# A change to a kernel

A Trainium2 kernel in Tile. Each change is traced through the code before it is run; then its result is given, and at the end why.

## The inputs

From the reference program:

~~~python
D_MODEL = 1024
BATCH = 1
SEQ = 1024
DEPTH = 1
DEC_BATCH = 8
DEC_SEQ = 1
PAST_LEN = 1024
PAGE_SIZE = 128
HEAD_DIM = 64
NSA_HEADS = 8
NSA_KV_HEADS = 2
NSA_REP = NSA_HEADS // NSA_KV_HEADS
CMP_LEN = 32
CMP_STRIDE = 16
SEL_LEN = 64
SEL_TOPK = 16
WINDOW = 512
Q_BLOCK = 128
ROPE_THETA = 10000.0
GDN_HEADS = 4
GDN_DK = 128
GDN_DV = 128
CONV_W = 4
GDN_CHUNK = 64
NSA_Q_W = NSA_HEADS * HEAD_DIM
NSA_KV_W = NSA_KV_HEADS * HEAD_DIM
GDN_QK_W = GDN_HEADS * GDN_DK
GDN_V_W = GDN_HEADS * GDN_DV
GDN_CONV_CH = 2 * GDN_QK_W + GDN_V_W
MIX_W = NSA_Q_W + GDN_V_W
IN_W = NSA_Q_W + 6 * NSA_KV_W + 3 * NSA_HEADS + GDN_CONV_CH + GDN_V_W + 2 * GDN_HEADS
_FF_RAW = -(-8 * D_MODEL // 3)
D_FF = -(-_FF_RAW // 256) * 256
NEG = -1e30
SEL_BONUS = 1e4
EPS = 1e-6
kernel_name = 'hybrid_nsa_gdn_decode_step'
F32 = jnp.float32
_drawn_inputs = setup_inputs
def setup_inputs(seed: int = 0) -> dict:
    key = jax.random.key(seed)
    ks = jax.random.split(key, 20)
    n_pages = PAST_LEN // PAGE_SIZE
    n_pool = DEC_BATCH * n_pages * 5 // 4
    w_buf = min(WINDOW, PAST_LEN)
    G, dh = NSA_KV_HEADS, HEAD_DIM
    nrm = jax.random.normal
    page_table = jax.random.permutation(ks[0], n_pool)[:DEC_BATCH * n_pages].reshape(DEC_BATCH, n_pages).astype(jnp.int32)
    return {
        'x_prompt': nrm(ks[1], (BATCH, SEQ, D_MODEL), F32),
        'x_sample': nrm(ks[2], (DEC_BATCH, DEC_SEQ, D_MODEL), F32),
        'cache_nsa_kv': nrm(ks[3], (DEPTH, n_pool, PAGE_SIZE, 4, G, dh), F32),
        'cache_nsa_win': nrm(ks[4], (DEPTH, DEC_BATCH, w_buf, 2, G, dh), F32),
        'state_gdn_S': 0.1 * nrm(ks[5], (DEPTH, DEC_BATCH, GDN_HEADS, GDN_DK, GDN_DV), F32),
        'state_gdn_conv': nrm(ks[6], (DEPTH, DEC_BATCH, CONV_W - 1, GDN_CONV_CH), F32),
        'page_table': page_table,
        'norm_mix': 1.0 + 0.02 * nrm(ks[7], (DEPTH, D_MODEL), F32),
        'w_in': nrm(ks[8], (DEPTH, D_MODEL, IN_W), F32) * D_MODEL ** -0.5,
        'nsa_cmp_pe': 0.1 * nrm(ks[9], (DEPTH, 2, CMP_LEN, dh), F32),
        'nsa_cmp_w': nrm(ks[10], (DEPTH, 2, CMP_LEN, dh, dh), F32) * (CMP_LEN * dh) ** -0.5,
        'gdn_conv_w': 0.5 * nrm(ks[11], (DEPTH, CONV_W, GDN_CONV_CH), F32),
        'gdn_a_log': jnp.log(jax.random.uniform(ks[12], (DEPTH, GDN_HEADS), F32, 1.0, 16.0)),
        'gdn_dt_bias': jnp.log(jnp.expm1(jax.random.uniform(ks[13], (DEPTH, GDN_HEADS), F32, 0.001, 0.1))),
        'gdn_norm': 1.0 + 0.02 * nrm(ks[14], (DEPTH, GDN_DV), F32),
        'w_out': nrm(ks[15], (DEPTH, MIX_W, D_MODEL), F32) * MIX_W ** -0.5,
        'norm_ffn': 1.0 + 0.02 * nrm(ks[16], (DEPTH, D_MODEL), F32),
        'w_gate_up': nrm(ks[17], (DEPTH, D_MODEL, 2 * D_FF), F32) * D_MODEL ** -0.5,
        'w_down': nrm(ks[18], (DEPTH, D_FF, D_MODEL), F32) * D_FF ** -0.5,
        'norm_final': 1.0 + 0.02 * nrm(ks[19], (D_MODEL,), F32),
    }
def setup_inputs(seed=0):
    import zlib
    import numpy as np
    out = dict(_drawn_inputs(seed))
    spreads = {}
    factors = {'gdn_norm': 6.652, 'norm_ffn': 4.133, 'norm_final': 2.824}
    for name, (base, spread) in spreads.items():
        noise = np.random.default_rng([zlib.crc32(name.encode()), seed]).standard_normal(out[name].shape)
        drawn = base * np.exp(spread * noise) if base else spread * noise
        out[name] = __import__('jax').numpy.asarray(drawn.astype(out[name].dtype))
    for name, factor in factors.items():
        out[name] = (out[name] * factor).astype(out[name].dtype)
    return out
~~~

## The kernel

This version passes the check below. Parts that the changes do not touch are left out, as marked.

~~~python
from contextlib import ExitStack
from itertools import chain
import numpy as np
import concourse.bass as bass
import concourse.tile as tile
from concourse import mybir
from concourse._compat import with_exitstack
F32 = mybir.dt.float32
F32R = mybir.dt.float32r
BF = mybir.dt.bfloat16
I32 = mybir.dt.int32
AF = mybir.ActivationFunctionType
OP = mybir.AluOpType
AX = mybir.AxisListType
D = 1024
T = 1024
NB = 8
NT = T + NB
CH = 344
FF = 2816
EPS = 1e-6
NEG = -1e30
PSUM = bass.MemoryType.PSUM
DRAM = bass.MemoryType.DRAM
ID, ONE, UIN, GSM, C2S, SEL, IDX, GE = 0, 128, 256, 384, 512, 528, 544, 560
BM, SB, MD, MW, MC, CW = 561, 565, 568, 696, 824, 1336
def _constants():
# ... lines 28 to 44 left out
    for b in range(8):
        end = np.arange(64)[None, :] * 16 + 31
        c[:, MC + 64 * b:MC + 64 * b + 64] = np.where(end > 128 * b + i[:, None], NEG, 0.0)
    inv = (10000.0 ** (-np.arange(32) * 2.0 / 64)).astype(np.float32)
    pos = np.minimum(np.arange(NT), T).astype(np.float32)
    ang = (pos[:, None] * inv[None, :]).astype(np.float64)
    co, si = np.cos(ang).astype(np.float32), np.sin(ang).astype(np.float32)
    rope = np.concatenate([co, co, si, -si], axis=1)
# ... lines 53 to 58 stand in the diff
    mm, tr = nc.tensor.matmul, nc.tensor.transpose
    V, S, G = nc.vector, nc.scalar, nc.gpsimd
    ld, send = nc.sync.dma_start, nc.sync.dma_start
    y_p, y_s, kv_p, win_p, S_p, conv_p, kv_s, win_s, S_s, conv_s = O
    xp = A['x_prompt'][0]
    xs = A['x_sample'].rearrange("b t d -> (b t) d")
    w_in = A['w_in'][0]
# ... lines 66 to 70 left out
    def pool(name, bufs=1, side="left", space=None):
        kw = {"space": space} if space is not None else {"side": side}
        return tc.tile_pool(name=name, bufs=bufs, reuse_waits="tile", **kw)
    dram = ctx.enter_context(tc.tile_pool(name="dram", bufs=1, space=DRAM))
    con = ctx.enter_context(pool("con"))
    q_scr = dram.tile([T, 512], F32, name="q_scr")
    w_scr = dram.tile([512, 256], F32, name="w_scr")
    c_scr = dram.tile([12, 128, T], F32, name="c_scr")
    z_scr = dram.tile([4, 128, T], F32, name="z_scr")
    u_scr = dram.tile([128, 32, 128], F32, name="u_scr")
    k_scr = dram.tile([8, 128, 2560], F32, name="k_scr")
    x_scr = dram.tile([2, 128, 32, 32], F32, name="x_scr")
    x2_scr = dram.tile([8, 128, 4, 128], F32, name="x2_scr")
# ... lines 84 to 90 stand in the diff
        tag = ALIAS.get(tag, tag) if tag not in ps_bufs else tag
        if tag == "g":
            return psg.tile([128, 512], F32, name="g", bufs=2)
        return ps_now[0].tile([128, 512], F32, name=tag, bufs=ps_bufs[tag])
    def psum_phase(p, **bufs):
        ps_now[0] = p
        ps_bufs.clear()
        ps_bufs.update(bufs)
    def schedule(*streams):
        clock = 0.0
        live = [[0.0, None, g] for g in streams]
        while live:
# ... lines 103 to 106 left out
            step = next(x[2], live)
# ... lines 108 to 114 left out
    def split(h, l, src):
        S.copy(h, src)
        V.tensor_tensor(l, src, h.bitcast(F32), op=OP.subtract)
    class Stores(list):
        def __init__(self, dma=None):
            self.dma = dma or send
        def flush(self):
            while self:
                self.dma(*self.pop(0))
        def put(self, dst, src):
            self.append((dst, src))
# ... lines 126 to 144 left out
    be = mp.tile([128, 9, 4], F32, name="be")
# ... lines 146 to 158 left out
        for _ in range(3):
# ... lines 160 to 166 left out
        S.activation(e, e, AF.Exp, scale=-1.0)
        s1, z2, r1 = (pool.tile(shape, F32, name=n) for n in ("sp1", "sp2", "spr"))
        V.tensor_scalar(s1, e, 2.0, None, op0=OP.add)
        V.reciprocal(s1, s1)
        V.tensor_tensor(s1, s1, e, op=OP.mult)
        V.tensor_tensor(z2, s1, s1, op=OP.mult)
# ... lines 173 to 175 left out
        V.scalar_tensor_tensor(r1, r1, 1.0, s1, op0=OP.add, op1=OP.mult)
        V.tensor_scalar(e, x, 0.0, None, op0=OP.max)
        V.scalar_tensor_tensor(r1, r1, 2.0, e, op0=OP.mult, op1=OP.add)
# ... lines 179 to 194 left out
        last = pc.tile([128, 12, 11], F32, name="last", bufs=1)
# ... lines 196 to 230 left out
        wh = pc.tile([128, 8, 128], F32R, name="ch_h")
        wl = pc.tile([128, 8, 128], F32R, name="ch_l")
        raw = pc.tile([128, 8, 128], F32, name="ch_raw")
        ld(raw, w_in[:, col:col + 128].rearrange("(k p) c -> p k c", p=128))
        S.copy(wh, raw)
        G.tensor_tensor(wl, raw, wh.bitcast(F32), op=OP.subtract)
# ... lines 237 to 245 left out
        p1 = left.enter_context(pool("p1", 1, "right"))
# ... lines 247 to 281 left out
        anchor, raws = [None], []
# ... lines 283 to 285 left out
                raw = raws[-1].tile([128, 352], F32, name="wraw", bufs=8 if len(raws) == 1 else 5)
# ... lines 287 to 290 left out
                h = pw.tile([128, 352], F32R, name="wh", bufs=10)
                l = pw.tile([128, 352], F32R, name="wl", bufs=10)
# ... lines 293 to 313 left out
                    q8 = pw.tile([128, 352], F32, name="q8", bufs=1)
# ... lines 315 to 378 left out
        first = ExitStack()
# ... lines 380 to 439 left out
        V.tensor_scalar(be, be, 1.0, None, op0=OP.add)
# ... lines 441 to 451 left out
        V.tensor_tensor(kgs, pt, gc, op=OP.subtract)
# ... lines 453 to 455 left out
    HB = [128, 4, 128]
    def sumsq(gw, pv, tag):
        sq = gw.tile(HB, F32, name="sq", bufs=1)
        S.activation(sq, pv, AF.Square)
        ss = gw.tile([128, 4], F32, name=tag + "ss")
        V.tensor_reduce(out=ss, in_=sq, op=OP.add, axis=AX.X)
        V.tensor_scalar(ss, ss, EPS, None, op0=OP.add)
# ... lines 463 to 480 left out
        G.affine_select(out=dc, in_=dc, compare_op=OP.is_ge, fill=0.0, base=0,
                        pattern=[[0, 4], [1, 128]], channel_multiplier=-1)
# ... lines 483 to 499 left out
        X = gw.tile([128, 32, 32], F32, name="X", bufs=1)
# ... lines 501 to 534 left out
            def both(lhs, rhs, then):
                for n in range(2):
                    p = four(lambda o, h: mm(o, lhsT=lhs[n][:, h], rhs=rhs[n][:, h], start=True, stop=True))
                    then(n, p)
# ... lines 539 to 543 left out
            Y, XTn, Xn, Z = tiles("Y"), tiles("XTn"), tiles("Xn"), tiles("Z")
# ... lines 545 to 614 left out
        t0 = slice(128 * c, 128 * c + 128)
# ... lines 616 to 648 left out
        V.tensor_tensor(aq, p, aq, op=OP.mult)
        G.tensor_tensor(qg, q_, qg, op=OP.mult)
# ... lines 651 to 657 left out
        t0 = slice(128 * c, 128 * c + 128)
        p = four(outp, "tp")
        sq = gw.tile(HB, F32, name="sq", bufs=1)
        S.activation(sq, p, AF.Square)
        os_ = gw.tile([128, 4], F32, name="oss")
        V.tensor_reduce(out=os_, in_=sq, op=OP.add, axis=AX.X)
# ... lines 664 to 678 left out
        for src in range(2):
# ... lines 680 to 689 left out
        for src in range(2):
# ... lines 691 to 703 left out
        for src in range(2):
# ... lines 705 to 745 left out
    def mixers(tail):
        with pool("mid") as mid, pool("psb", space=PSUM) as ps:
            psum_phase(ps, S=3, X=2, O=1)
            rest = front()
            ckt_, cvn_, gsc_ = (mid.tile(sh, F32, name=n) for sh, n in
                                (([128, 9, 64], "ckt"), ([64, 9, 128], "cvn"), ([128, 8, 24], "gsc")))
            V.memset(ckt_[:, :, 63], 0.0)
            sv.update(ckt=ckt_, cvn=cvn_, gsc=gsc_)
            cw, cst = compress_setup(mid)
            def attention_main():
                yield lambda: "gdn" in start and "nat2" in start
                with pool("at", 2) as at:
                    with pool("ac", 1) as tmp:
                        yield from compress_prompt(tmp, cw, cst)
                    with pool("as", 1) as tmp:
                        for g in range(2):
                            start["stack", g] = yield from attention_stacks(at, tmp, g)
                    yield lambda: "nat" in start
                    start.update(free=1)
                    with pool("aq", 2) as aq, pool("aw", 2) as aw:
                        start.update(aq=aq, aw=aw)
                        yield lambda: done["P"] == 17
            start, done = {}, dict(Q=0, A=0, F=0, C=0, P=0, W=0)
# ... lines 769 to 775 stand in the diff
            neg = lg.tile([128, 8, 24], F32, name="neg")
            V.tensor_scalar(neg, gab[:, :8, :24], -1.0, None, op0=OP.mult)
            V.tensor_copy(sv['gsc'].rearrange("p i (g b h) -> p i g h b", g=2, b=3),
                          softplus(lg, neg, [128, 8, 24]).rearrange("p i (g h b) -> p i g h b", g=2, b=3))
        yield from gdn_prepare(start)
        yield from gdn_scan(start)
        start.update(gdn=1)
        yield lambda: "free" in start and done["C"] >= 1
        yield from sample_gdn()
        yield from sample_attention(cw, cst)
        hT = start["hT"] = residual_tiles(tail.enter_context(pool("ht", 1, "right")))
        rn = start["rn"] = tail.enter_context(pool("rn", 1, "right")).tile([128, 9], F32, name="rn")
        with pool("rs", 1, "right") as op:
# ... lines 789 to 799 stand in the diff
            yield lambda: "aq" in start and done["A"] >= u - 1 and done["C"] >= u - 3
            q = load_queries(start["aq"], g, i)
# ... lines 802 to 805 left out
    def attention_maxima(start, done):
        for u, (i, g) in enumerate(UNITS):
# ... lines 808 to 871 left out
        t0 = slice(128 * i, 128 * i + 128)
        qn = aw.tile([128, 4, 64], F32, name="qn")
        ld(qn, q_scr[t0, 256 * g:256 * g + 256].rearrange("p (h d) -> p h d", d=64))
        q2 = aw.tile([128, 4, 2, 64], F32R, name="q2")
# ... lines 876 to 889 left out
        w0 = 128 * max(0, i - 4)
        return 128 * (i + 1), w0, 128 * (i + 1) - w0
    def score_maxima(aw, st, q, g, i):
        nk, w0, nw_ = window(i)
# ... lines 894 to 952 left out
        V.tensor_tensor(sm, sm, pw.bitcast(F32), op=OP.mult)
        s1, t1, z2, r1 = (aw.tile(sh, F32, name=n) for n in ("s1", "t1", "z2", "r1"))
        V.tensor_scalar(s1, sm, 1.0, None, op0=OP.add)
# ... lines 956 to 958 left out
        V.tensor_tensor(z2, t1, t1, op=OP.mult)
# ... lines 960 to 966 left out
        V.scalar_tensor_tensor(r1, r1, 1.0, t1, op0=OP.add, op1=OP.mult)
# ... lines 968 to 981 left out
        nk, w0, nw_ = window(i)
# ... lines 983 to 988 left out
        O = bank("O")
# ... lines 990 to 993 left out
        late = []
# ... lines 995 to 1016 left out
        t0 = slice(128 * i, 128 * i + 128)
# ... lines 1018 to 1036 left out
        sq = gw.tile([128, 64], F32, name="sg_sq", bufs=1)
        csf = cs[:, 0:8].rearrange("p m b -> p (m b)")
        V.tensor_tensor(sq, csf, csf, op=OP.mult)
# ... lines 1040 to 1050 left out
        V.tensor_tensor(qk, q_, k_, op=OP.mult)
# ... lines 1052 to 1078 left out
        V.tensor_tensor(vn, vn, bt, op=OP.mult)
        V.tensor_tensor(o, pv[:, :, 0], eg, op=OP.mult)
        V.tensor_tensor(qk, qk, vn, op=OP.mult)
        V.tensor_tensor(o, o, qk, op=OP.add)
# ... lines 1083 to 1097 left out
        sq = gw.tile([128, 32], F32, name="sg_sq2", bufs=1)
        of = o.rearrange("p h b -> p (h b)")
        V.tensor_tensor(sq, of, of, op=OP.mult)
# ... lines 1101 to 1105 left out
        V.tensor_tensor(of, of, ro, op=OP.mult)
        S.activation(zs, zs, AF.Silu)
        V.scalar_tensor_tensor(o, o, nw, zs, op0=OP.mult, op1=OP.mult)
# ... lines 1109 to 1116 left out
        G.iota(io, pattern=[[0, 1]], base=0, channel_multiplier=1)
# ... lines 1118 to 1141 left out
        V.tensor_scalar(gt, gt, 1.0, None, op0=OP.add)
# ... lines 1143 to 1162 left out
                ks = sw.tile([128, 1024], F32, name="ks", bufs=4)
# ... lines 1164 to 1191 left out
                kw = sw.tile([128, 512], F32, name="kw", bufs=4)
# ... lines 1193 to 1310 left out
    CUTS = ((0, 384), (384, 384), (768, 264))
# ... lines 1312 to 1315 left out
        at.tiles, at.pool = H, hp
        return at
    def residual(op, hT):
        for t in range(9):
            n, c0 = (128, 128 * t) if t < 8 else (NB, T)
            raw = op.tile([128, D], F32, name="xraw", bufs=1)
            ld(raw[:n], xp[c0:c0 + n] if t < 8 else xs)
            x = op.tile([128, D], F32R, name="xr", bufs=1)
            ld(x[:n].bitcast(F32), raw[:n])
            for k4 in range(2):
                p = bank("g")
                pv = p.rearrange("p (k t) -> p k t", k=4)
                for k in range(4):
                    kk = 4 * k4 + k
# ... lines 1330 to 1349 stand in the diff
            out.append((k, h, l))
        return out
# ... lines 1352 to 1358 stand in the diff
        keep = Stores()
        for m in range(8):
            wh, wl = w.pop(0)
            p = bank("g")
            for i, (k, mh, ml) in enumerate(mix):
                for j, (x, y) in enumerate(((wh, mh), (wh, ml), (wl, mh))):
                    mm(p[:, :n], lhsT=x[:, k], rhs=y[:, :n], start=i == 0 and j == 0, stop=i == 7 and j == 2)
                if i % 2 and i < 7:
                    yield 0.96, OGAP
            V.tensor_tensor(hT(m, t0), hT(m, t0), p[:, :n], op=OP.add)
# ... lines 1369 to 1377 stand in the diff
        a0, n0 = CUTS[c]
# ... lines 1379 to 1388 stand in the diff
        v = op.tile([128, 3], F32, name="vo", bufs=1)
        V.memset(v, 1.0)
# ... lines 1391 to 1411 stand in the diff
        def parts(n, src):
            t = B[n]
            for k in (slice(0, 2), slice(2, 4)):
                S.copy(t[0][:, k], src[:, k])
                (G if k.start else V).tensor_tensor(t[1][:, k], src[:, k], t[0][:, k].bitcast(F32), op=OP.subtract)
                yield
        def sub(out, x, y):
# ... lines 1419 to 1434 stand in the diff
    W_GU = A['w_gate_up'][0]
    count = {"raw": 0, "si": 0}
    def ring(gw, kind, first, shape, dtype=F32):
        n = count[kind]
        count[kind] += 1
        return gw.tile(shape, dtype, name=f"q{first + n % 3}")
    def gu_raw(gw, k2, cols, slot=None):
        raw = gw.tile([128, 4, 256], F32, name=f"q{slot}") if slot else ring(gw, "raw", 7, [128, 4, 256])
        n = 256 // len(cols)
        for x, o in enumerate(cols):
            i = ld(raw[:, :, n * x:n * x + n], W_GU[512 * k2:512 * k2 + 512, o:o + n].rearrange("(k p) c -> p k c", p=128))
        return raw, i
    def wsplit(dst, src, eng=None):
# ... lines 1448 to 1479 stand in the diff
        for k2 in range(2):
            raw, i = gu_raw(gw, k2, (o,))
            r.append(raw)
        if u % 2 and u // 2 < NB:
            with tc.issue_after(i.ins):
                ld(win_s[u // 2, 0:511], win_c[u // 2, 1:512])
        return r
    WS, WL = (V, V), (V, G)
    def both(x, y):
        for _ in zip(x, y):
            yield
        yield from y
    def run(plan, n):
        for x in range(n):
# ... lines 1494 to 1524 stand in the diff
            tag, b = ORDER[n]
            new = (tag, q) not in banks
            if new:
                banks[tag, q] = bank(tag)
            p = banks[tag, q][:, :258]
            bh, bl = B[b]
            for k in range(nk):
                c = slice(128 * k, 128 * k + 128)
                for j, (x, y) in enumerate(((0, bh), (0, bl), (1, bh))):
                    mm(p, lhsT=w[n][:, x, c], rhs=y[:, k, 258 * q:258 * q + 258], start=new and k == 0 and j == 0,
                       stop=k == nk - 1 and j == 2, skip_group_check=True)
            yield q, n, p
            next(prep, None)
    SERIAL = [(q, n) for q in range(2) for n in range(7)]
    PAIRED = [(q, n) for n in range(7) for q in range(2)]
    def gate_pair(gw, B, w, prep):
        out = []
        for q, n, p in pair_products(B, w, 4, prep, SERIAL):
            if n == 0:
                si = ring(gw, "si", 10, [128, 4, 258])
# ... lines 1545 to 1561 left out
    def up_pair(tw, B, w, prep, sis, j, keep):
        for q, n, p in pair_products(B, w, 4, prep, SERIAL):
            si = sis[q]
# ... lines 1565 to 1587 left out
    def combo(pools, b, x, shape, dtype=F32R):
        name = SLOT[b]
        return pools[name[0] == "T"].tile(shape, dtype, name=name + "hl"[x])
    def group_raw(gw, g):
        r = [gw.tile([128, NT], F32, name=f"q{x}") for x in range(4)]
        for x in range(4):
            ld(r[x], g_scr[1 + 4 * g + x])
        return r
    POOLED = ()
    def group_build(pools, r, g, C, spare=None):
        n1, n2 = slice(0, HN), slice(HN, NT)
        plan = {}
        def loc(x, t):
            return [r[x + k][:, t] for k in range(2)]
        b11, b12, b21, b22 = loc(0, n1), loc(0, n2), loc(2, n1), loc(2, n2)
        def part(step, b, src):
            def hi():
                c = combo(pools, b, g % 2, [128, 2, 2, HN])
                C[b] = c[:, 0], c[:, 1]
                for k in range(2):
                    S.copy(c[:, 0, k], src[k])
            def lo():
                for k in range(2):
                    (G if k and b in POOLED and g else V).tensor_tensor(
                        C[b][1][:, k], src[k], C[b][0][:, k].bitcast(F32), op=OP.subtract)
            plan.setdefault(step, []).append(hi)
            plan.setdefault(step + (1 if spare is not None else 3), []).append(lo)
        def sub(step, o, a, b, eng=G):
            def f():
                for k in range(2):
                    eng.tensor_tensor(o[k], a[k], b[k], op=OP.subtract)
            plan.setdefault(step, []).append(f)
        if spare is not None:
            t1 = [spare[:, k] for k in range(2)]
            sub(1, t1, b12, b11)
            sub(3, b12, b22, b12)
            part(7, (0, 0), b11)
            part(8, "T3", b12)
            sub(8, b11, b22, t1, V)
            part(9, "T2", b11)
            part(10, (1, 0), b21)
            sub(11, b21, b21, b11)
            part(11, "T1", t1)
# ... lines 1631 to 1648 stand in the diff
        g, m = v // 4, v % 4
        ld(raw, A['w_down'][0, 128 + 512 * g:640 + 512 * g, 256 * m:256 * m + 256].rearrange("(k p) c -> p k c", p=128))
# ... lines 1651 to 1666 stand in the diff
        ld(gf, _ap(A['norm_final'], 0, [[0, 128], [1, D]]))
        for x, j in enumerate((0, 21)):
            for dst, b, src in ((gs, ((0, 0), "T3")[x], g_scr[j]),
                                (wd, ("T2", (1, 0))[x], A['w_down'][0, 128 * j:128 * j + 128])):
                n = src.shape[-1]
                raw = gw.tile([128, n], F32, name=f"q{2 * x + (dst is wd)}")
                ld(raw, src)
                t = combo(pools, b, 1, [128, 2, n])
                S.copy(t[:, 0], raw)
                G.tensor_tensor(t[:, 1], raw, t[:, 0].bitcast(F32), op=OP.subtract)
                dst.append((t[:, 0], t[:, 1]))
                yield
        yield gs, wd, gf
    def last_down(fw, pools, acc, gs, wd, gf):
        for t in (8, 0, 1, 2, 3, 4, 5, 6, 7):
            c0 = 128 * t if t < 8 else NT - 128
            y = combo(pools, ("T4", (1, 1))[t % 2], 1, [128, D], F32)
            p = ps_now[0].tile([128, 1024], F32, name="Y", bufs=3)
            for hf in range(2):
# ... lines 1686 to 1690 left out
                for m in range(4 * hf, 4 * hf + 4):
                    mm(p[:, 128 * m:128 * m + 128], lhsT=acc(m, slice(c0, c0 + 128)), rhs=ident, start=False,
                       stop=m == 4 * hf + 3)
            ss = fw.tile([128, 1], F32, name="yss", bufs=2)
            S.activation(y, p, AF.Square, accum_out=ss)
            V.tensor_scalar(ss, ss, 1.0 / D, EPS, op0=OP.mult, op1=OP.add)
            rs = rsqrt(fw, ss, [128, 1], "y")
            V.scalar_tensor_tensor(y, p, rs, gf, op0=OP.mult, op1=OP.mult)
            if t < 8:
                ld(y_p[0, c0:c0 + 128], y)
# ... lines 1701 to 1743 stand in the diff
            keep = Stores()
            raws = pair_raw(gw, 1)
            C = [{} for _ in range(5)]
            for u in range(20):
                if u < 19:
                    w_next, a = unit_weights(gw, hT.pool, u + 1, raws)
                    prep = pair_weights(w_next, *a)
                    if u < 18:
                        raws = pair_raw(gw, u + 2)
                else:
                    gr = group_raw(gw, 0)
                    w_next = down_tiles(gw, tw, 0)
                    a = [down_raw(gw, v) for v in range(2)]
                    spare = gw.tile([128, 2, HN], F32, name="q11")
                    prep = both(pair_weights(w_next, *a[0]), group_build(pools, gr, 0, C[0], spare))
                if u % 2 == 0:
                    sis = gate_pair(gw, B, w, prep)
                else:
                    up_pair(tw, B, w, prep, sis, 1 + u // 2 * 2, keep)
                for _ in prep:
# ... lines 1764 to 1802 stand in the diff
            last_down(gw, pools, acc, *[x for x in last if x][0])
_INS = ['x_prompt', 'x_sample', 'cache_nsa_kv', 'cache_nsa_win', 'state_gdn_S', 'state_gdn_conv', 'page_table',
        'norm_mix', 'w_in', 'nsa_cmp_pe', 'nsa_cmp_w', 'gdn_conv_w', 'gdn_a_log', 'gdn_dt_bias', 'gdn_norm',
        'w_out', 'norm_ffn', 'w_gate_up', 'w_down', 'norm_final']
_OUTS = [(1, 1024, 1024), (8, 1, 1024), (1, 1, 1024, 4, 2, 64), (1, 1, 512, 2, 2, 64), (1, 1, 4, 128, 128),
         (1, 1, 3, 1536), (1, 8, 1, 4, 2, 64), (1, 8, 512, 2, 2, 64), (1, 8, 4, 128, 128), (1, 8, 3, 1536)]
def kernel(**inputs):
    import concourse.bacc as _bacc
    from concourse.bass_utils import run_bass_kernel_spmd as _run
    nc = _bacc.Bacc("TRN2", target_bir_lowering=False, num_devices=1)
    arrays, args = {}, {}
# ... lines 1814 to 1816 left out
    for name, a in data.items():
        arrays[f"in_{name}_dram"] = a
        args[name] = nc.dram_tensor(f"in_{name}_dram", a.shape, mybir.dt.from_np(a.dtype), kind="ExternalInput").ap()
# ... lines 1820 to 1824 left out
~~~

## The check

Each version is built for the chip and then run in the instruction-level simulator with its race detector on. The run must end, and the outputs must be finite and agree with the reference within bounds. A version can fail by a data race, a semaphore race, a deadlock, NaN or inf, wrong values, a read of memory that it has not written, or a refusal by the build. The simulator fills memory that was never written with NaN and refuses most reads of bytes that still belong to an earlier tile. Tile gives a tile its slot at its first write; tiles of one tag take their slots in the order in which the code first writes them, while other ready work may be reordered; a deadlock over slots is found when the kernel is built.

## Change 1, to the kernel above

~~~diff
--- before.py
+++ after.py
@@ -53,6 +53,16 @@
     return c, rope
 def _ap(a, off, pat):
     return bass.AP(tensor=a.tensor, offset=a.offset + off, ap=[list(p) for p in pat])
+class InOrder:
+    def __init__(self, tc, engine):
+        self.tc, self.engine = tc, engine
+    def __getattr__(self, name):
+        op = getattr(self.engine, name)
+        def issue(*args, **kw):
+            i = op(*args, **kw)
+            self.tc.keep_in_program_order(i)
+            return i
+        return issue
 @with_exitstack
 def hybrid_step(ctx, tc, A, O, phases=9, mix=None):
     nc = tc.nc
@@ -84,7 +94,8 @@
     h_scr = dram.tile([8, 128, NT], F32, name="h_scr")
     g_scr = dram.tile([22, 128, NT], F32, name="g_scr")
     m_scr = dram.tile([D, NT], F32, name="m_scr") if mix is None else mix
-    psg = ctx.enter_context(tc.tile_pool(name="psg", bufs=2, space=PSUM))
+    psg_stack = ctx.enter_context(ExitStack())
+    psg = psg_stack.enter_context(tc.tile_pool(name="psg", bufs=2, space=PSUM))
     ps_now, ps_bufs = [None], {}
     ALIAS = {"mm": "X", "tp": "S", "gd": "g"}
     def bank(tag="mm"):
@@ -769,7 +780,7 @@
             schedule(rest(start), attention_main(), small_streams(cw, cst, start, done, tail), attention_post(start, done),
                      attention_queries(start, done), attention_offsets(start, done), attention_maxima(start, done),
                      attention_values(start, done))
-        return start["hT"], start["rn"], start["oq"], start["op"]
+        return start["hT"], start["rn"], start["oq"], start["op"], start["last"]
     def small_streams(cw, cst, start, done, tail):
         yield lambda: "k" in start
         with pool("lg", 1, "left") as lg:
@@ -789,11 +800,13 @@
             yield from residual(op, hT)
         op = start["op"] = tail.enter_context(ExitStack())
         op = start["oq"] = start["op"].enter_context(pool("oq", 1, "right"))
-        for c in range(3):
+        for c in range(2):
             last = max(u for u, (i, g) in enumerate(UNITS) if i < 3 * c + 3)
             yield from out_proj(op, hT, c, lambda: done["W"] > last)
-            if c < 2:
-                norm_stats(op, hT, rn, c)
+            for _ in norm_stats(op, hT, rn, c):
+                pass
+        start["last"] = ([out_weights(op, m) for m in range(2)], out_mix(op, 2, (4, 5, 6, 7)),
+                         [out_raw(op, m) for m in (2, 3)])
     UNITS = [(i, g) for i in (2,1,0,5,4,3,7,6) for g in range(2)]
     def attention_queries(start, done):
         for u, (i, g) in enumerate(UNITS):
@@ -1330,20 +1343,30 @@
                     tr(pv[:, k, :n].bitcast(F32R), x[:n, 128 * kk:128 * kk + 128], identr[:n, :n])
                 S.copy(hT.tiles[k4][:, :, c0:c0 + n], pv[:, :, :n])
                 yield 0.25, 0.5
-    def out_weights(op, c, m):
-        raw = op.tile([128, 8, 128], F32, name="woraw", bufs=2)
+    def out_raw(op, m, gw=None, slot=None):
+        raw = gw.tile([128, 8, 128], F32, name=f"q{slot}") if slot else op.tile([128, 8, 128], F32, name="woraw", bufs=2)
         ld(raw, A['w_out'][0, :, 128 * m:128 * m + 128].rearrange("(k p) c -> p k c", p=128))
-        wh = op.tile([128, 8, 128], F32R, name="woh", bufs=2)
-        wl = op.tile([128, 8, 128], F32R, name="wol", bufs=2)
+        return raw
+    def out_weights(op, m, raw=None, gw=None, slots=None, eng=None):
+        raw = out_raw(op, m) if raw is None else raw
+        if slots:
+            wh, wl = (gw.tile([128, 8, 128], F32R, name=f"q{x}") for x in slots)
+        else:
+            wh = op.tile([128, 8, 128], F32R, name="woh", bufs=2)
+            wl = op.tile([128, 8, 128], F32R, name="wol", bufs=2)
         S.copy(wh, raw)
-        (G if c < 2 else V).tensor_tensor(wl, raw, wh.bitcast(F32), op=OP.subtract)
+        (eng or G).tensor_tensor(wl, raw, wh.bitcast(F32), op=OP.subtract)
         return wh, wl
+    def mix_raw(op, c, k, name="mraw"):
+        a, n = CUTS[c]
+        raw = op.tile([128, 384], F32, name=name, bufs=2)
+        ld(raw[:, :n], m_scr[128 * k:128 * k + 128, a:a + n])
+        return raw
     def out_mix(op, c, ks):
-        a, n = CUTS[c]
+        n = CUTS[c][1]
         out = []
         for k in ks:
-            raw = op.tile([128, 384], F32, name="mraw", bufs=2)
-            ld(raw[:, :n], m_scr[128 * k:128 * k + 128, a:a + n])
+            raw = mix_raw(op, c, k)
             h = op.tile([128, 384], F32R, name="mh", bufs=8)
             l = op.tile([128, 384], F32R, name="ml", bufs=8)
             split(h[:, :n], l[:, :n], raw[:, :n])
@@ -1352,7 +1375,7 @@
     def out_proj(op, hT, c, ready):
         a, n = CUTS[c]
         t0 = slice(a, a + n)
-        w = [out_weights(op, c, m) for m in range(2)]
+        w = [out_weights(op, m) for m in range(2)]
         mix = out_mix(op, c, (4, 5, 6, 7))
         yield ready
         mix += out_mix(op, c, (0, 1, 2, 3))
@@ -1369,9 +1392,14 @@
             keep.flush()
             keep.put(h_scr[m][:, t0], hT(m, t0))
             if m < 6:
-                w.append(out_weights(op, c, m + 2))
+                w.append(out_weights(op, m + 2))
             yield 0.96, OGAP
         keep.flush()
+    def out_part(p, w, mix, ks, n):
+        for i in ks:
+            k, mh, ml = mix[i]
+            for j, (x, y) in enumerate(((0, mh), (0, ml), (1, mh))):
+                mm(p, lhsT=w[x][:, k], rhs=y[:, :n], start=i == 0 and j == 0, stop=i == 7 and j == 2)
     def pieces(c):
         return [(x, a, min(128, CUTS[c][1] - a)) for x, a in enumerate(range(0, CUTS[c][1], 128))]
     def norm_stats(op, hT, r, c):
@@ -1379,10 +1407,16 @@
         t0 = slice(a0, a0 + n0)
         acc = op.tile([128, 384], F32, name="sqo", bufs=2)
         S.activation(acc[:, :n0], hT(0, t0), AF.Square)
-        for m in range(1, 8):
-            sq = op.tile([128, 384], F32, name="mraw", bufs=2)
-            S.activation(sq[:, :n0], hT(m, t0), AF.Square)
-            (V if m % 2 or c == 2 else G).tensor_tensor(acc[:, :n0], acc[:, :n0], sq[:, :n0], op=OP.add)
+        yield
+        sq = []
+        for m in range(1, 9):
+            if m < 8:
+                sq.append(op.tile([128, 384], F32, name="mraw", bufs=2))
+                S.activation(sq[-1][:, :n0], hT(m, t0), AF.Square)
+            if m > 1:
+                (V if m % 2 == 0 or c == 2 else G).tensor_tensor(acc[:, :n0], acc[:, :n0], sq[m - 2][:, :n0], op=OP.add)
+            if m < 8:
+                yield
         p = bank("g")
         for x, a, n in pieces(c):
             mm(p[:n, x:x + 1], lhsT=acc[:, a:a + n], rhs=ones[:, 0:1], start=True, stop=True)
@@ -1391,21 +1425,29 @@
         for x, a, n in pieces(c):
             V.tensor_scalar(v[:n, x:x + 1], p[:n, x:x + 1], 1.0 / D, EPS, op0=OP.mult, op1=OP.add)
         V.tensor_copy(r[:, 3 * c:3 * c + 3], rsqrt(op, v, [128, 3], "f"))
+        yield
     HN = NT // 2
     def norm_ffn(op, hT, r, B, gff, c):
         a0, n0 = CUTS[c]
-        p = ps_now[0].tile([128, 1024], F32, name="Y", bufs=2)
+        p = bank("Y")
         for x, a, n in pieces(c):
             mm(p[:, a:a + n], lhsT=bc(r[:n, 3 * c + x:3 * c + x + 1], 128), rhs=ident[:n, :n], start=True, stop=True)
-        for m in range(8):
-            h = hT(m, slice(a0, a0 + n0))
-            V.scalar_tensor_tensor(h, h, gff[:, m:m + 1], p[:, :n0], op0=OP.mult, op1=OP.mult)
-            for nh in range(2):
-                a, b = max(a0, HN * nh), min(a0 + n0, HN * nh + HN)
-                if a < b:
-                    hi, lo = (t[:, m % 4, a - HN * nh:b - HN * nh] for t in B[m // 4, nh])
-                    S.copy(hi, hT(m, slice(a, b)))
-                    (G if m % 2 else V).tensor_tensor(lo, hT(m, slice(a, b)), hi.bitcast(F32), op=OP.subtract)
+        yield
+        low = []
+        for m in range(9):
+            late, low = low, []
+            if m < 8:
+                h = hT(m, slice(a0, a0 + n0))
+                V.scalar_tensor_tensor(h, h, gff[:, m:m + 1], p[:, :n0], op0=OP.mult, op1=OP.mult)
+                for nh in range(2):
+                    a, b = max(a0, HN * nh), min(a0 + n0, HN * nh + HN)
+                    if a < b:
+                        hi, lo = (t[:, m % 4, a - HN * nh:b - HN * nh] for t in B[m // 4, nh])
+                        S.copy(hi, hT(m, slice(a, b)))
+                        low.append((lo, hT(m, slice(a, b)), hi.bitcast(F32)))
+            for x in late:
+                (V if m % 2 and c == 2 else G).tensor_tensor(*x, op=OP.subtract)
+            yield
     def token_sums(hT, B, hp, tw):
         ha, hb = hT.tiles
         n1, n2 = slice(0, HN), slice(HN, NT)
@@ -1419,16 +1461,17 @@
             V.tensor_tensor(out, x, y, op=OP.subtract)
         for n in ("T3", "T2", "T1"):
             B[n] = [tw.tile([128, 4, HN], F32R, name=n + x) for x in "hl"]
-        sub(ha[:, :, n1], ha[:, :, n2], ha[:, :, n1])
-        yield
-        sub(ha[:, :, n2], hb[:, :, n2], ha[:, :, n2])
-        yield
+        def both(out, x, y):
+            for k in (slice(0, 2), slice(2, 4)):
+                sub(out[:, k], x[:, k], y[:, k])
+                yield
+        yield from both(ha[:, :, n1], ha[:, :, n2], ha[:, :, n1])
+        yield from both(ha[:, :, n2], hb[:, :, n2], ha[:, :, n2])
         yield from parts("T3", ha[:, :, n2])
-        sub(hb[:, :, n2], hb[:, :, n2], ha[:, :, n1])
-        yield
+        yield from both(hb[:, :, n2], hb[:, :, n2], ha[:, :, n1])
         yield from parts("T2", hb[:, :, n2])
         yield from parts("T1", ha[:, :, n1])
-        sub(hb[:, :, n1], hb[:, :, n1], hb[:, :, n2])
+        yield from both(hb[:, :, n1], hb[:, :, n1], hb[:, :, n2])
         yield "end"
         B["T4"] = [hp.tile([128, 4, HN], F32R, name=f"b01{x}") for x in "hl"]
         yield from parts("T4", hb[:, :, n1])
@@ -1448,32 +1491,33 @@
         h, l = (dst[:, x].rearrange("p (k c) -> p k c", c=128) for x in range(2))
         S.copy(h, src)
         (eng or V).tensor_tensor(l, src, h.bitcast(F32), op=OP.subtract)
-    def pair_tiles(gw, ht, u):
+    def pair_tiles(gw, ht, u, slots=range(7)):
         if u % 2 == 0:
-            return [gw.tile([128, 2, 512], F32R, name=f"q{x}") for x in range(7)]
+            return [gw.tile([128, 2, 512], F32R, name=f"q{x}") for x in slots]
         a = ht.tile([128, 4, 2, 512], F32R, name="hTa")
         b = ht.tile([128, 3, 2, 512], F32R, name="hTb")
         return [a[:, x] for x in range(4)] + [b[:, x] for x in range(3)]
-    def plain_weights(gw, j, dst):
-        for k2 in range(2):
-            raw, _ = gu_raw(gw, k2, (128 * j, FF + 128 * j), 7 + k2)
+    def plain_weights(gw, j, dst, slots, eng=None):
+        raws = [gu_raw(gw, k2, (128 * j, FF + 128 * j), slots[k2])[0] for k2 in range(2)]
+        for k2, raw in enumerate(raws):
             for x in range(2):
-                wsplit(dst[2 * x + k2], raw[:, :, 128 * x:128 * x + 128])
-        return dst
+                yield
+                wsplit(dst[2 * x + k2], raw[:, :, 128 * x:128 * x + 128], eng)
     PIECES = ((0, 258), (258, 258), (516, 252), (768, 264))
-    def plain_piece(gw, B, w, si, q):
+    def plain_piece(gw, B, w, si, q, between):
         a, n = PIECES[q]
         nh = a // HN
         t0 = slice(a - HN * nh, a - HN * nh + n)
-        ps = []
         for x in range(2):
             p = bank()
             dense(p[:, :n], lambda k: w[2 * x + k // 4][:, 0, 128 * (k % 4):128 * (k % 4) + 128],
                   lambda k: w[2 * x + k // 4][:, 1, 128 * (k % 4):128 * (k % 4) + 128],
                   lambda k: B[k // 4, nh][0][:, k % 4, t0], lambda k: B[k // 4, nh][1][:, k % 4, t0], 8)
-            ps.append(p)
-        S.activation(si[:, a:a + n], ps[0][:, :n], AF.Silu)
-        V.tensor_tensor(si[:, a:a + n], si[:, a:a + n], ps[1][:, :n], op=OP.mult)
+            if x == 0:
+                S.activation(si[:, a:a + n], p[:, :n], AF.Silu)
+            else:
+                V.tensor_tensor(si[:, a:a + n], si[:, a:a + n], p[:, :n], op=OP.mult)
+            between()
     def pair_raw(gw, u):
         o = FF * (u % 2) + 128 * (1 + 2 * (u // 2))
         r = []
@@ -1494,31 +1538,35 @@
             for f in plan.get(x, ()):
                 f()
             yield
-    def parts(plan, step, dst, src, eng, lag=1):
-        plan.setdefault(step, []).append(lambda: S.copy(dst[0], src))
+    def parts(plan, step, dst, src, eng, lag=2):
+        plan.setdefault(step, []).append(lambda: S.copy(dst()[0], src))
         plan.setdefault(step + lag, []).append(
-            lambda: eng.tensor_tensor(dst[1], src, dst[0].bitcast(F32), op=OP.subtract))
+            lambda: eng.tensor_tensor(dst()[1], src, dst()[0].bitcast(F32), op=OP.subtract))
     def pair_weights(w, a11, a12, a21, a22):
         plan = {}
         def part(step, n, src, eng):
-            parts(plan, step, [w[n][:, x].rearrange("p (k c) -> p k c", c=128) for x in range(2)], src, eng)
+            def dst():
+                return [w[n][:, x].rearrange("p (k c) -> p k c", c=128) for x in range(2)]
+            parts(plan, step, dst, src, eng)
         def add(step, eng, out, x, y, op):
             plan.setdefault(step, []).append(lambda: eng.tensor_tensor(out, x, y, op=op))
         part(0, 0, a11, V)
-        add(1, WS[0], a11, a11, a21, OP.subtract)
-        part(2, 1, a11, V)
-        add(3, WS[1], a11, a22, a11, OP.subtract)
+        add(3, V, a11, a11, a21, OP.subtract)
         part(3, 3, a12, V)
-        part(4, 2, a11, V)
+        part(4, 1, a11, V)
         add(5, G, a21, a21, a22, OP.add)
-        add(6, G, a12, a12, a11, OP.subtract)
-        part(7, 4, a21, V)
-        part(8, 5, a22, WL[0])
-        part(9, 6, a12, WL[1])
-        return run(plan, 14)
+        part(6, 5, a22, V)
+        add(7, V, a11, a22, a11, OP.subtract)
+        part(8, 2, a11, V)
+        add(9, G, a12, a12, a11, OP.subtract)
+        part(9, 4, a21, V)
+        part(12, 6, a12, G)
+        return run(plan, 15)
+    def pair_blocks(raws):
+        return [r[:, :, 128 * x:128 * x + 128] for x in range(2) for r in raws]
     def unit_weights(gw, ht, u, raws):
-        return pair_tiles(gw, ht, u), [r[:, :, 128 * x:128 * x + 128] for x in range(2) for r in raws]
-    ORDER = ("X", (0, 0)), ("V", "T3"), ("X", "T2"), ("g", (1, 0)), ("X", "T1"), ("V", "T4"), ("X", (1, 1))
+        return pair_tiles(gw, ht, u), pair_blocks(raws)
+    ORDER = ("X", (0, 0)), ("V", "T3"), ("X", "T2"), ("Y", (1, 0)), ("X", "T1"), ("V", "T4"), ("X", (1, 1))
     def pair_products(B, w, nk, prep, order):
         banks = {}
         for q, n in order:
@@ -1631,18 +1679,17 @@
             part(12, "T4", b21)
             part(13, (1, 1), b22)
             return run(plan, 15)
-        e = 4
         part(0, (0, 0), b11)
-        sub(e, b11, b12, b11)
-        part(e, (1, 0), b21)
-        sub(2 * e, b12, b22, b12)
-        part(3 * e, "T3", b12)
-        part(3 * e, "T1", b11)
-        sub(4 * e, b12, b22, b11)
-        part(5 * e, "T2", b12)
-        part(6 * e, (1, 1), b22)
-        sub(6 * e, b21, b21, b12)
-        part(7 * e + 2, "T4", b21)
+        part(1, (1, 0), b21)
+        part(2, (1, 1), b22)
+        sub(4, b11, b12, b11)
+        sub(8, b12, b22, b12)
+        sub(12, b22, b22, b11)
+        sub(16, b21, b21, b22)
+        part(14, "T1", b11)
+        part(18, "T3", b12)
+        part(22, "T2", b22)
+        part(28, "T4", b21)
         return run(plan, 36)
     def down_raw(gw, v):
         raw = gw.tile([128, 4, 256], F32, name=f"q{9 - v % 2}")
@@ -1651,16 +1698,31 @@
         return [raw[:, 2 * k:2 * k + 2, 128 * x:128 * x + 128] for x in range(2) for k in range(2)]
     def down_tiles(gw, tw, v):
         t = [(tw if x == 13 else gw).tile([128, 2, 2, 256], F32R, name=f"q{x}")
-             for x in ((10, 11, 12, 13) if v % 2 else (4, 5, 6, 7))]
+             for x in ((13, 11, 12, 10) if v % 2 else (4, 5, 6, 7))]
         return [t[n // 2][:, n % 2] for n in range(7)]
     def down_pair(C, w, acc, m, prep, first):
-        for q, n, p in pair_products(C, w, 2, prep, PAIRED):
+        banks = {}
+        for n, (tag, b) in enumerate(ORDER):
+            new = tag not in banks
+            if new:
+                banks[tag] = ps_now[0].tile([128, 2, 512], F32, name="Z", bufs=4)
+            p = banks[tag][:, :, :258]
+            bh, bl = C[b]
+            for q in range(2):
+                for k in range(2):
+                    c = slice(128 * k, 128 * k + 128)
+                    for j, (x, y) in enumerate(((0, bh), (0, bl), (1, bh))):
+                        mm(p[:, q], lhsT=w[n][:, x, c], rhs=y[:, k, 258 * q:258 * q + 258],
+                           start=new and k == 0 and j == 0, stop=k == 1 and j == 2, skip_group_check=True)
+                if not q:
+                    next(prep, None)
             m1, h = ((0, 0), (1, 1), (1, 0), (0, 0), (1, 1), (1, 0), (0, 1))[n]
-            a = acc(m + m1, slice(HN * h + 258 * q, HN * h + 258 * q + 258))
+            a = acc(m + m1, slice(HN * h, HN * h + HN)).rearrange("p (q n) -> p q n", q=2)
             if first and n in (0, 1, 2, 6):
                 S.copy(a, p)
             else:
                 V.tensor_tensor(a, a, p, op=OP.add)
+            next(prep, None)
     def last_weights(gw, pools):
         gs, wd = [], []
         gf = combo(pools, "T1", 1, [128, D], F32)
@@ -1701,43 +1763,115 @@
             else:
                 ld(y_s[:, 0], y[120:128])
     tail = ExitStack()
-    hT, rn, oq, op_stack = mixers(tail)
+    hT, rn, oq, op_stack, last_out = mixers(tail)
     mix_stack.close()
+    NM = [3]
     with tail, pool("hn") as hp, pool("gw") as gw:
         gff = gw.tile([128, 8], F32, name="gff")
         ld(gff, _ap(A['norm_ffn'], 0, [[1, 128], [128, 8]]))
         B = {(k, n): [hp.tile([128, 4, HN], F32R, name=f"b{k}{n}{x}") for x in "hl"] for k in range(2) for n in range(2)}
         with pool("psc", space=PSUM) as ps:
-            psum_phase(ps, mm=2)
-            for c in range(2):
-                norm_ffn(oq, hT, rn, B, gff, c)
-            w0 = plain_weights(gw, 0, [gw.tile([128, 2, 512], F32R, name=f"q{x}") for x in range(4)])
+            psum_phase(ps, mm=4, Y=2)
+            S, V, G = InOrder(tc, S), InOrder(tc, V), InOrder(tc, G)
+            op = oq
+            wo, mix, wraw = last_out
+            wraw.append(out_raw(op, 4, gw, 12))
+            w0 = [gw.tile([128, 2, 512], F32R, name=f"q{x}") for x in range(4)]
+            p0 = plain_weights(gw, 0, w0, (8, 7))
+            next(p0)
+            n2 = CUTS[2][1]
+            cut = slice(CUTS[2][0], NT)
+            norm = [norm_ffn(op, hT, rn, B, gff, c) for c in range(3)]
+            raws = [mix_raw(op, 2, k, ("mraw", "sqo")[k // 2]) for k in range(4)]
+            next(norm[0])
+            banks = []
+            NE = 5
+            for m in range(NE):
+                if m > 1:
+                    wo.append(out_weights(op, m, wraw[m - 2], gw, ((4, 5), (6, 9), (10, 11))[m - 2], (V, G)[m % 2]))
+                banks.append(bank("g" if m % 3 == 2 else "mm")[:, :n2])
+                out_part(banks[m], wo[m], mix, range(4), n2)
+            def mixes(ks):
+                for k in ks:
+                    h = op.tile([128, 384], F32R, name="mh", bufs=8)
+                    l = op.tile([128, 384], F32R, name="ml", bufs=8)
+                    split(h[:, :n2], l[:, :n2], raws[k][:, :n2])
+                    mix.append((k, h, l))
+            for x in range(3):
+                next(norm[0])
+            mixes((0, 1))
+            next(norm[0])
+            mixes((2, 3))
+            for _ in norm[0]:
+                pass
+            next(norm[1])
+            stats = norm_stats(op, hT, rn, 2)
+            keep = Stores()
+            for m in range(8):
+                if m >= NE:
+                    banks.append(bank("g" if m % 3 == 2 else "mm")[:, :n2])
+                out_part(banks[m], wo[m], mix, range(4, 8) if m < NE else range(8), n2)
+                V.tensor_tensor(hT(m, cut), hT(m, cut), banks[m], op=OP.add)
+                keep.flush()
+                keep.put(h_scr[m][:, cut], hT(m, cut))
+                next(stats)
+                if m < 2:
+                    wo.append(out_weights(op, m + 5, eng=(V, G)[m]))
+                elif m == 2:
+                    wo.append(out_weights(op, 7, None, gw, (4, 5), G))
+                next(norm[1], None)
+                if m > 2:
+                    next(p0, None)
+            keep.flush()
+            for x in norm[0], norm[1], p0:
+                for _ in x:
+                    pass
             s0, s1 = (ring(gw, "si", 10, [128, NT]) for _ in range(2))
-            plain_piece(gw, B, w0, s0, 0)
-            w1 = plain_weights(gw, 21, [gw.tile([128, 2, 512], F32R, name=f"q{x}") for x in (4, 5, 6, 9)])
-            plain_piece(gw, B, w0, s0, 1)
-            norm_stats(oq, hT, rn, 2)
-            norm_ffn(oq, hT, rn, B, gff, 2)
-            op_stack.close()
-            tw = tail.enter_context(pool("tw", 1, "right"))
-            sums = token_sums(hT, B, hp, tw)
-            plain_piece(gw, B, w1, s1, 0)
-            plain_piece(gw, B, w1, s1, 1)
-            next(sums)
-            next(sums)
-            for x in (2, 3):
-                for w, si in ((w0, s0), (w1, s1)):
-                    plain_piece(gw, B, w, si, x)
-                    for _ in range(3):
-                        if next(sums, "end") == "end":
-                            break
+            w1 = [gw.tile([128, 2, 512], F32R, name=f"q{x}") for x in (4, 5, 6, 9)]
+            p1 = plain_weights(gw, 21, w1, (7, 8))
+            todo, pools = [], [hp]
+            def last_norm():
+                next(stats)
+                yield
+                yield from p1
+                next(norm[2])
+                yield
+                yield from norm[2]
+                op_stack.close()
+                pools.append(tail.enter_context(pool("tw", 1, "right")))
+                todo.append(token_sums(hT, B, hp, pools[1]))
+            early = last_norm()
+            def before():
+                for _ in range(3):
+                    next(early, None)
+            def after():
+                for _ in range(2):
+                    if todo and next(todo[0], "end") == "end":
+                        todo.clear()
+            plain_piece(gw, B, w0, s0, 0, lambda: next(early))
+            plain_piece(gw, B, w0, s0, 1, before)
+            plain_piece(gw, B, w0, s0, 2, before)
+            for _ in early:
+                pass
+            sums, tw = todo[0], pools[1]
+            for x in range(3):
+                plain_piece(gw, B, w1, s1, x, after)
+            raws = pair_raw(gw, 0)
+            plain_piece(gw, B, w0, s0, 3, after)
+            w, a = pair_tiles(gw, None, 0, range(4)), pair_blocks(raws)
+            first = pair_weights(w, *a)
+            def ahead():
+                for _ in range(3):
+                    next(first)
+                after()
+            plain_piece(gw, B, w1, s1, 3, ahead)
             ld(g_scr[0], s0)
             ld(g_scr[21], s1)
+        psg_stack.close()
         with pool("psd", space=PSUM) as ps:
-            psum_phase(ps, X=4, V=2)
-            pools = (hp, tw)
-            w, a = unit_weights(gw, hT.pool, 0, pair_raw(gw, 0))
-            for _ in pair_weights(w, *a):
+            psum_phase(ps, X=4, V=2, Y=2)
+            w += pair_tiles(gw, None, 0, range(4, 7))
+            for _ in first:
                 next(sums, None)
             for _ in sums:
                 pass
@@ -1764,39 +1898,41 @@
                     pass
                 w = w_next
             keep.flush()
+        with pool("psf", space=PSUM) as ps:
+            psum_phase(ps)
             acc = residual_tiles(hT.pool)
-            ld(acc.tiles[0][:, 2:4], h_scr[2:4].rearrange("m p n -> p m n"))
-            ld(acc.tiles[1], h_scr[4:8].rearrange("m p n -> p m n"))
-            res = combo(pools, (1, 1), 1, [128, 2, NT], F32)
-            ld(res, h_scr[0:2].rearrange("m p n -> p m n"))
             a = a[1]
             last = []
             for v in range(20):
                 g, i = v // 4, v % 4
-                if i == 0:
-                    if g < 4:
-                        build = group_build(pools, group_raw(gw, g + 1), g + 1, C[g + 1])
-                    else:
-                        build = last_weights(gw, pools)
                 wp = iter(())
                 if v < 19:
                     w_next = down_tiles(gw, tw, v + 1)
                     wp = pair_weights(w_next, *a)
                     if v < 18:
                         a = down_raw(gw, v + 2)
+                if i == 0:
+                    if g < 4:
+                        res = combo(pools, "T4", (g + 1) % 2, [128, 2, NT], F32)
+                        ld(res, h_scr[2 * g:2 * g + 2].rearrange("m p n -> p m n"))
+                        build = group_build(pools, group_raw(gw, g + 1), g + 1, C[g + 1])
+                    else:
+                        build = last_weights(gw, pools)
                 def steps():
                     for n in range(14):
                         next(wp, None)
                         if i or n > 11:
                             last.append(next(build, None))
                         yield
-                down_pair(C[g], w, acc, 2 * i, steps(), v == 0)
+                down_pair(C[g], w, acc, 2 * i, steps(), g == 0)
                 for _ in wp:
                     pass
                 if i == 3:
                     last += list(build)
-                if v == 0:
-                    G.tensor_tensor(acc.tiles[0][:, 0:2], acc.tiles[0][:, 0:2], res, op=OP.add)
+                if i == g < 4:
+                    for m in range(2):
+                        a_, r_ = acc(2 * g + m, slice(0, NT)), res[:, m]
+                        G.tensor_tensor(a_, a_, r_, op=OP.add)
                 w = w_next
         with pool("pse", space=PSUM) as ps:
             psum_phase(ps)
~~~

### Trace

1. Diff, in order.
   - `InOrder` wraps an engine and calls `keep_in_program_order` on each instruction.
   - `psg` gets its own stack.
   - The third `out_proj` cut leaves `small_streams`; `last` carries weights, mix tiles and raws.
   - `out_raw`, `out_weights`, `mix_raw`, `out_part` are split out, with slots q4 to q12.
   - `norm_stats`, `norm_ffn` become generators; `norm_ffn` takes bank `Y`.
   - `token_sums` works in halves.
   - `pair_tiles`, `plain_weights`, `plain_piece`, `parts`, `pair_weights` get new slots and lags.
   - `ORDER` uses `Y` for `g`.
   - `group_build` has a new plan; `down_pair` uses two-bank `Z` tiles.
   - The driver interleaves all of this. `psf` is a new PSUM phase. `res` moves from slot (1,1) to slot `T4`, one load per group, added when `i == g < 4`.

2. PSUM space. `psc` has mm=4, Y=2, plus 2 `g` banks: 8. `psd` has X=4, V=2, Y=2: 8, after `psg_stack.close()`. `Z` is `[128, 2, 512]` F32, 4 KiB or 2 banks, times 4: 8. `pse` has `Y` of 2 banks times 3: 6. All fit. `ORDER` no longer names `g`, so the printed products after the close do not ask for it.

3. Final projection banks. m=0,1,3,4 take the four `mm` banks, m=2 a `g` bank. m=5 takes the second `g` bank; m=6 and 7 reuse `mm` banks after the adds of m=0 and 1, which are written before them. The stats bank is a third `g`, after m=2 was added. No circular wait shows.

4. Do the weights survive? `woh` has two buffers: m=0,1 held, m=5 first written after `out_part` of m=0, m=6 after that of m=1. m=7 takes q4,q5 after m=2's last product. m=4 reads raw q12 and writes q10,q11. The last raws use `mraw` for k=0,1 and `sqo` for k=2,3, two buffers each. These are split before `norm_stats(…, 2)` starts writing those tags. They close.

5. Accumulation in `down_pair`. `new` is computed once per product, before the q loop, and is true only for the first product of a tag. Each q lies in its own 2 KiB bank, so `start` for q=0 and q=1 clears separate banks; k=0, j=0 carries it. Later X products add on set bits, as `ORDER` wants. The reader view `acc(...)` of 516 columns splits into 2 by 258, matching `p`. For g=0, n in (0,1,2,6) covers each quadrant (0,0), (1,1), (1,0), (0,1) first by copy, so every `acc` byte is written before an add. This closes.

6. Is each residual added once? `res` holds `h_scr[2g:2g+2]`. The adds come at v=0, 5, 10, 15, into rows 0-1, 2-3, 4-5, 6-7. The indices are right.

7. Which slot does `res` share? `combo(pools, "T4", (g + 1) % 2, …)` is called beside `group_build(pools, …, g + 1, …)`. Inside that, `combo(pools, b, g % 2, …)` with its g equal to g+1 gives the same name for b="T4". `hn` and `tw` have one buffer. So `res` of group g and the new T4 of group g+1 occupy one slot. The T4 tile's first write waits until every access of `res`, the G add included, is done. Sizes agree: 2·1032 and 2·2·516 words.

8. When is T4 written? `steps()` advances `build` only at indices 12, 13 for i=0: plan steps 0, 1. i=1 runs steps 2 to 15, i=2 runs 16 to 29, i=3 starts at 30. `part(28, "T4", b21)` puts `hi` at step 28, which is index 12 of the i=2 pair. `lo` is at 28+3=31, index 1 of the i=3 pair. For g=0 the add is at the end of v=0 and T4 at v=2; for g=1 add v=5, T4 v=6. Both are ordered well.

9. g=2: T4's `hi` is at v=10 index 12; the add is at the end of v=10. Is that circular? `S.copy` of T4 waits for the G add. The add needs V's adds of v=10, the last just after index 12, and these need only products on C[2] and weights ready since v=9. G's weight `lo` at step 14 needs the S copy at step 12, and `next(wp, None)` precedes `build`, so it stands before the blocked copy. T4's `lo` on V comes only in v=11. No cycle; this one just finishes.

10. g=3: `if g < 4` still builds group 4, since g=3. T4's `hi` is at v=14 index 12, into slot (3+1)%2=0. `res` of group 3 lies in that same slot and is read when i == g == 3, at the end of v=15. The chain is:
   - `S.copy(c[:, 0, k], src[k])` of T4 in v=14 waits for the G add of v=15, which still reads `res`.
   - That add reads `acc(6)` and `acc(7)`, so it waits for the V adds of v=15.
   - V's T4 `lo` is written at v=15 index 1, right after the n=0 add; it reads the T4 `hi` and so waits for the S copy.
   - The V adds for n=1 to 6 of v=15 stand behind that `lo` on V.

11. Could a reorder free it? Before the change, V might take the adds ahead of `lo`. Now `S, V, G = InOrder(tc, S), InOrder(tc, V), InOrder(tc, G)` rebinds the closure names before this phase, and both `lo` (`else V`) and `down_pair`'s `V.tensor_tensor` go through it. V is fixed in program order. The weight copies on S for v=16 also stand behind the T4 copy, and their V `lo` parts stand before the later V adds, a second circle. POOLED is empty, so T4 `lo` is never on G. The default `eng=G` in `sub` keeps the unwrapped engine, but those subtracts do not break the circle. The Trainium skill says ScalarE and VectorE queues are strict FIFO, so the emitted order cannot be passed on the chip either.

12. Weighing. The body of `keep_in_program_order` is not in the code; by its name it fixes the order used above. The PSUM groups, bank counts, projection slots and first writes of `acc` close. The slot circle at v=14/15 uses printed constants and depends on no timing: the T4 write waits for `res`, `res` waits for V, V waits for T4. A slot deadlock is found when the kernel is built, before any value is compared. The forecast is a deadlock.

Verdict before the run: it deadlocks (chance of passing: 9 in 100).

### Result

The version deadlocked.

~~~text
DeadlockException: Deadlock detected!
Tile T1l_19857 (needed by I-19858, InstDMACopy from kernel.py::1729) is waiting for a slot of tag 'T1l' (without tag= or offset=, a tile's tag is its name) of pool 'tw' (bufs=1); all of that tag's slots are held by T1l_18952.
Tile q2_19891 (needed by I-19892, InstDMACopy from kernel.py::1735) is waiting for a slot of tag 'q2' (without tag= or offset=, a tile's tag is its name) of pool 'gw' (bufs=1); all of that tag's slots are held by q2_19230.
Tile q3_19903 (needed by I-19904, InstDMACopy from kernel.py::1735) is waiting for a slot of tag 'q3' (without tag= or offset=, a tile's tag is its name) of pool 'gw' (bufs=1); all of that tag's slots are held by q3_19231.
Tile q9_19751 (needed by I-19752, InstDMACopy from kernel.py::1697) is waiting for a slot of tag 'q9' (without tag= or offset=, a tile's tag is its name) of pool 'gw' (bufs=1); all of that tag's slots are held by q9_19494.
Tile b01h_19614 (needed by I-19615, InstTensorCopy from kernel.py::62) is waiting for a slot of tag 'b01h' (without tag= or offset=, a tile's tag is its name) of pool 'hn' (bufs=1); all of that tag's slots are held by b01h_19226.
Tile q8_19881 (needed by I-19882, InstDMACopy from kernel.py::1697) is waiting for a slot of tag 'q8' (without tag= or offset=, a tile's tag is its name) of pool 'gw' (bufs=1); all of that tag's slots are held by q8_19629.
If the tiles on a line above must be live at the same time, raise bufs= for their tag or give some of them another tag.
  line 1957, in kernel: with tile.TileContext(nc) as tc:
~~~

## Trying a fix

Step 10 found this circle. `b01h_19614` is the group-4 `T4` tile, needed by the wrapped copy at line 62, and the holder `b01h_19226` is the group-3 `res`. The add must precede plan step 28, so it moves to `i == 1` for groups 1 to 3.

~~~diff
--- before.py
+++ after.py
@@ -1930,5 +1930,5 @@
                 if i == 3:
                     last += list(build)
-                if i == g < 4:
+                if g < 4 and i == min(g, 1):
                     for m in range(2):
                         a_, r_ = acc(2 * g + m, slice(0, NT)), res[:, m]
~~~

The adds now end v=0, 5, 9 and 13, while the T4 copies come at v=2, 6, 10 and 14, so each slot is free without waiting for later vector work. Every row was first written in group 0, and each residual is still added once. The final weights also take free slots by the recount. The risk is a second fault in lines left out or in the new in-order projection phase, where values were never compared. Chance of passing: 83 in 100.

The patched version passed the check.

The run confirms that the build now ends and the outputs agree; the patched version was not run on a chip. The patch cures the fault and keeps `res` in the T4 slot. "Must precede plan step 28" is false: group 2's add stood after that step, and step 9 found no cycle there. Group 1 was already at `i == 1`, so the add moves for groups 2 and 3 alone. `i == min(g, 2)` would likely do, untested.

## Why change 1 failed

A single-buffer slot passes to its next writer only after the last reader of the tile in it; this comes from the code and the message. It is a circle when that reader needs work queued, in program order, behind the waiting writer or behind work that reads what this writer writes. Here it is the latter: V's adds of v=15 stand behind the T4 `lo`, which reads the waiting copy. Before the change `res` was loaded once, into slot (1,1), and added after v=0, while group 1's tile for that slot was copied at v=2.

On a chip. The build stops while the instructions are being ordered, so no program exists and nothing reaches a chip.

The trace in hindsight. The forecast was right, and step 10 decided it. Recounted, 2+14+14 = 30 steps are taken before i=3, so step 28 is index 12 of v=14 and step 31 is index 1 of v=15. One remark in step 11 is false: `def sub(step, o, a, b, eng=G)` stands inside `group_build`, so its default is taken at each call, after the rebinding, and is the wrapped `G`. The circle does not rest on it.

Step 9's finding that group 2 gets through fits the message: its slot would be `b01l`, which is not listed. The second circle of step 11, weight copies behind the T4 copy, has the same root, and the patched version lacks it. Steps 11 and 12 took `keep_in_program_order` from its name, its body not being printed.

To carry over. When a temporary borrows a single-buffer slot that a stepped plan will write, count in steps where that write falls and check in every round that the temporary's last reader stands earlier, or at least needs nothing queued behind that write or behind a reader of it, above all once the engines are held in program order.
